# A change to a kernel

A Trainium2 kernel in raw Bass. Each change is traced through the code before it is run; then its result is given, and at the end why.

## The inputs

From the reference program:

~~~python
D_MODEL = 1024
BATCH = 1
SEQ = 512
DEPTH = 1
MLA_HEADS = 8
MLA_NOPE = 64
MLA_ROPE = 32
MLA_V = 64
MLA_Q_LORA = 512
MLA_KV_LORA = 256
DIL_HEADS = 8
DIL_HEAD_DIM = 64
DIL_PATTERNS = ((128, 1), (512, 4), (2048, 16))
DIL_WIDTH = DIL_HEADS * DIL_HEAD_DIM
MIX_WIDTH = MLA_HEADS * MLA_V + DIL_WIDTH
IN_COLS = MLA_Q_LORA + MLA_KV_LORA + MLA_ROPE + 3 * DIL_WIDTH
SPLITS = (MLA_Q_LORA,
          MLA_Q_LORA + MLA_KV_LORA,
          MLA_Q_LORA + MLA_KV_LORA + MLA_ROPE,
          MLA_Q_LORA + MLA_KV_LORA + MLA_ROPE + DIL_WIDTH,
          MLA_Q_LORA + MLA_KV_LORA + MLA_ROPE + 2 * DIL_WIDTH)
D_FF = 2816
CONV_WIDTH = 3
ROPE_THETA = 10000.0
EPS = 1e-6
Q_BLOCK = 128
NEG_INF = -1e30
DEPTH_2 = 2
MIX_WIDTH_2 = D_MODEL
DA_WIDTH = MIX_WIDTH_2 // 2
SC_WIDTH = MIX_WIDTH_2 // 4
LRU_WIDTH = MIX_WIDTH_2 - DA_WIDTH - SC_WIDTH
DA_HEAD_DIM = 64
DA_HEADS = DA_WIDTH // (2 * DA_HEAD_DIM)
NUM_BUCKETS = 32
MAX_DISTANCE = 128
SUBLN_EPS = 1e-5
SC_KERNEL = 3
def setup_inputs(seed=0):
    out = dict(first_inputs(seed))
    for name, value in second_inputs(seed + 1).items():
        if name != "x":
            out[name + "_2"] = value
    return out
def setup_inputs(seed=0):
    import zlib
    import numpy as np
    out = dict(_drawn_inputs(seed))
    spreads = {}
    factors = {'g_mix_norm': 5.883,
     'g_q_lat': 8.0,
     'g_kv_lat': 3.434,
     'g_mla_q_nope': 8.0,
     'g_mla_q_pe': 8.0,
     'g_mla_k_nope': 8.0,
     'g_mla_k_pe': 8.0,
     'g_dil_q': 8.0,
     'g_dil_k': 8.0,
     'b_conv': 4.054,
     'ffn1_norm_2': 4.244,
     'lam_k1_2': 5.199,
     'lam_k2_2': 8.0,
     'subln_gain_2': 20.081,
     'lru_conv_b_2': 113.392,
     'lru_ba_2': 200.0,
     'lru_bx_2': 200.0,
     'ffn2_norm_2': 6.284,
     'final_norm_2': 20.871,
     'lru_wa_2': 28.008,
     'lru_lambda_2': 25.312,
     'lru_conv_w_2': 8.0,
     'lru_wx_2': 8.0}
    for name, (base, spread) in spreads.items():
        noise = np.random.default_rng([zlib.crc32(name.encode()), seed]).standard_normal(out[name].shape)
        drawn = base * np.exp(spread * noise) if base else spread * noise
        out[name] = __import__('jax').numpy.asarray(drawn.astype(out[name].dtype))
    for name, factor in factors.items():
        out[name] = (out[name] * factor).astype(out[name].dtype)
    return out
~~~

## The kernel

This version passes the check below. Parts that the changes do not touch are left out, as marked.

~~~python
from contextlib import ExitStack
import math
import numpy as np
import concourse.bass as bass
from concourse import mybir
from concourse.alu_op_type import AluOpType as ALU
ACT = mybir.ActivationFunctionType
F32 = mybir.dt.float32
F32R = mybir.dt.float32r
I32 = mybir.dt.int32
P = 128
S = 512
D = 1024
DT = D // P
FF = 2816
FT = FF // P
HALF = FT // 2
UB = 16
LAYERS = 2
NEG = -1e30
TILE = S * 4
FFNS = ("c", "10", "20", "11", "21")
ADA_EARLY = 8
U_ADA = 24
HEADS = 16
Z_HOST = (6, 8, 10, 12, 18, 14, 16)
Z_UNITS = (6, 8, 10, 12, 14, 16)
IN2_ORDER = (0, 2, 4, 1, 3, 6, 7, 8, 5, 9, 10)
def ffn_units(f):
    names = []
    for i in range(HALF):
        names += [("gate" + f, i), ("up" + f, i)]
    return names + [("down" + f, 3 * c + part) for c in range(4) for part in range(3)]
def split_units():
    names = [("lat", n) for n in range(3)] + [("z", 18), ("qb", 0), ("qb", 1), ("kvb", 0)] + [("z", f) for f in Z_UNITS]
    names += [("wo", n) for n in range(4)]
    for f in FFNS:
        if f[0] == "2":
            names += [("in2" + f[1], n) for n in IN2_ORDER] + [("wout" + f[1], n) for n in range(4)]
        names += ffn_units(f)
    return names
UNITS = split_units()
UNIT = {name: n for n, name in enumerate(UNITS)}
N_QB, N_KVB, N_WO = UNIT["qb", 0], UNIT["kvb", 0], UNIT["wo", 0]
N_GATE, N_UP = UNIT["gatec", 0], UNIT["upc", 0]
ADA_AFTER = {("qb", 0): (8,), ("qb", 1): (9,), ("kvb", 0): (10,), ("z", 8): (11, 12),
             ("z", 10): (13, 14), ("z", 12): (15, 16), ("z", 14): (17, 18), ("z", 16): (19,)} | {("upc", 2 * n + 2): (20 + n,) for n in range(4)}
BY_DVE = tuple(range(ADA_EARLY, U_ADA))
EARLY = (4, 0, 5, 1, 6, 2, 7, 3)
def stream_order():
    out = []
    for name in UNITS:
        out.append(name)
        out += [("ada", a) for a in ADA_AFTER.get(name, ())]
    return out
STREAM = stream_order()
AT = {name: v for v, name in enumerate(STREAM)}
U_PAD = 0
def stored_order():
    out = [("ada", a) for a in range(ADA_EARLY, U_ADA)]
    out += [("lat", n) for n in range(3)] + [("qb", 0), ("qb", 1), ("kvb", 0)] + [("z", f) for f in Z_HOST]
    out += [("w_o", n) for n in range(4)]
    for f in FFNS:
        if f[0] == "2":
            out += [("in2" + f[1], n) for n in range(11)] + [("pad", f)] + [("w_out" + f[1], n) for n in range(4)]
        out += ffn_units(f)
    return out + [("pad", 0), ("pad", 1)]
STORED = {name: v for v, name in enumerate(stored_order())}
U_ALL = len(STORED)
def column_plan():
    at, n = {}, 0
    for name, w in (("c", 8), ("b_ada", 48), ("g_mix", 8), ("g_q_lat", 4), ("g_kv_lat", 2), ("g_q", 1),
                    ("g_k", 1), ("g_dq", 1), ("g_dk", 1), ("g_ffn", 8), ("w_conv0", 44), ("w_conv1", 44),
                    ("w_conv2", 44), ("b_conv", 44), ("final", 8), ("ffn1_0", 8), ("freq_dil", 1), ("freq_mla", 1)):
        at[name] = n
        n += w
    return at, n
def layer_plan():
    at, n = {}, 0
    for name, w in (("ffn1", 8), ("mix", 8), ("ffn2", 8), ("next", 8), ("subln", 1), ("sc_w", 6), ("lru_w", 8),
                    ("lru_b", 2), ("lambda", 2), ("ba", 2), ("bx", 2), ("lam", 4), ("lam_init", 1),
                    ("sub_scale", 1)):
        at[name] = n
        n += w
    return at, n
COL, NCOL = column_plan()
LCOL, NLCOL = layer_plan()
CONST = {name: n * P for n, name in enumerate(("ident", "ones", "perm64", "permq"))}
# ... lines 89 to 98 stand in the diff
C2 = float(np.round((TWO_PI - C1) * 2 ** 22) / 2 ** 22)
C3 = TWO_PI - C1 - C2
MAGIC = 1.5 * 2 ** 23
LOG_EXP = "natural_log_exp_and_others"
SUB_EPS = 1e-5
class Signals:
    def __init__(self, nc, ctx):
        self.nc, self.ctx = nc, ctx
        self.sems, self.count, self.value, self.built = {}, {}, {}, False
    def inc(self, kind, *step, by=1):
        if kind not in self.sems:
            self.sems[kind] = self.ctx.enter_context(self.nc.semaphore("s_" + kind))
        self.count[kind] = self.count.get(kind, 0) + by
        if self.built:
            assert self.value[step] == (kind, self.count[kind]), (kind, step)
        else:
            assert step not in self.value, step
            self.value[step] = (kind, self.count[kind])
        return self.sems[kind], by
    def land(self, kind, *step):
        return self.inc(kind, *step, by=16)
    def at(self, *step):
        if not self.built:
            return None, 0
        kind, v = self.value[step]
        return self.sems[kind], v
class Mute:
    def __getattr__(self, name):
        return self
    def __call__(self, *args, **kw):
        return self
def build(nc, wstream, ada_in, x_in, pos_in, cols_in, layer_in, const_in, strip_in, bucket_in, rel_in, lru_in, y_out):
    scratch = nc.dram_tensor("bias_by_distance", (8, 640), F32, kind="Internal").ap()
    strips_dram = nc.dram_tensor("bias_strips", (8, P, S), F32, kind="Internal").ap()
    with ExitStack() as ctx:
        sig = Signals(nc, ctx)
        inc, land, at = sig.inc, sig.land, sig.at
        top = [-(-nc.sbuf_base // 64) * 64]
        def place(name, shape, dt=F32, where=None):
            if where is None:
                where = top[0]
                top[0] += -(-int(np.prod(shape[1:])) * 4 // 32) * 32
                assert top[0] <= nc.sbuf_usable_end, name
            return nc.alloc_sbuf_tensor_at(name, shape, dt, offset=where)
        raw = [place(f"raw{s}", [P, UB, P]) for s in range(2)]
        whi = [place(f"whi{s}", [P, UB, P], F32R) for s in range(2)]
        wlo = [place(f"wlo{s}", [P, UB, P], F32R) for s in range(2)]
        x = place("x", [P, DT, S])
        ahi = place("ahi", [P, DT, S], F32R)
        alo = place("alo", [P, DT, S], F32R)
        big = top[0]
        hhi = place("hhi", [P, FT, S], F32R)
        hlo = place("hlo", [P, FT, S], F32R)
        def region(name, tile, shape, dt=F32):
            return place(name, shape, dt, big + int(tile * TILE))
        const = place("const", [P, len(CONST) * P])
        cols = place("cols", [P, NCOL])
        lc = [place(f"lc{l}", [P, NLCOL]) for l in range(LAYERS)]
        bd = [place(f"bd{l}", [P, 4, P]) for l in range(LAYERS)]
        mod = place("mod", [P, 48])
        gcol = place("gcol", [P, 16])
        small = place("small", [P, 16])
        own = place("own", [P, 8])
        sel = place("sel", [P, 250])
        gains = place("gains", [P, 4])
        lsmall = [place(f"lsmall{l}", [P, 32]) for l in range(LAYERS)]
        sq = [place(f"sq{s}", [P, S]) for s in range(2)]
        tmp = [place(f"tmp{s}", [P, S]) for s in range(4)]
        at_rstd = top[0]
        rstd = place("rstd", [P, S])
        stat = [place(f"stat{s}", [P, 16]) for s in range(4)]
        ps = ctx.enter_context(nc.psum_tensor("ps", [P, 8, S], F32))
        early = region("early", 0, [P, ADA_EARLY, UB, P])
        c32 = region("c32", 33.25, [P, DT, 32])
        part = [region(f"part{i}", 42 + 0.5 * i, [P, 2 * P]) for i in range(4)]
        lat_hi, lat_lo = region("lat_hi", 0, [P, 4, S], F32R), region("lat_lo", 4, [P, 4, S], F32R)
        zq, zk = region("zq", 0, [P, 4, S]), region("zk", 4, [P, 4, S])
        kpe = region("kpe", 8, [P, S])
        qn, qp, kn = region("qn", 17, [P, 4, S]), region("qp", 21, [P, 2, S]), region("kn", 4, [P, 4, S])
        qt, kt_ = region("qt", 9, [P, 8, S]), region("kt", 17, [P, 8, S])
# ... lines 179 to 233 left out
        def bank(b, m=P, n=S, lo=0):
# ... lines 235 to 280 left out
        def pe_program(pe):
# ... lines 282 to 419 left out
                    u, m = N_KVB, P
                    blocks = [(*kv_weights(kt, 1, P * t[1], m), kv_hi[:, kt, :], kv_lo[:, kt, :]) for kt in range(2)]
                if before(PROJECTED, t, 2):
                    pe.wait_ge(*at("tile", before(PROJECTED, t, 2)))
                pe.wait_ge(*at("lo", u))
                for n, (wh, wl, hi, lo) in enumerate(blocks):
                    pe.matmul(bank(b, m), wh, hi, start=(n == 0), stop=False)
                    pe.matmul(bank(b, m), wl, hi, start=False, stop=False)
                    ins = pe.matmul(bank(b, m), wh, lo, start=False, stop=(n == len(blocks) - 1))
                ins.then_inc(*(inc("unit", "unit", u) if t in UNIT_ENDS else inc("tile_mm", "tile_mm", t)))
            def statistics(t):
                n = NORMED.index(t)
                pe.wait_ge(*at("tile", t))
                if t == "pe":
                    ins = pe.matmul(bank(3), sel[0:96, SEL_PE:SEL_PE + P], sq[n % 2][0:96, :], start=False, stop=False)
                elif t[0] == "qn":
                    w = SEL_Z + 16 - 2 * t[1]
                    ins = pe.matmul(bank(3), sel[:, w:w + P], sq[n % 2][:], start=False, stop=False)
                elif t[0] == "qp":
                    w = SEL_P + 4 - 4 * t[1]
                    ins = pe.matmul(bank(3), sel[:, w:w + P], sq[n % 2][:], start=False, stop=(t[1] == 1))
                elif t[0] == "kn":
                    w = SEL_Z + 16 - 2 * t[1]
                    ins = pe.matmul(bank(2), sel[:, w:w + P], sq[n % 2][:], start=False, stop=(t[1] == 3))
                else:
                    w = SEL_Z + 16 - 2 * t[1]
                    pe.wait_ge(*at("sin", ("qp", 0)))
                    ins = pe.matmul(bank(7), sel[:, w:w + P], sq[n % 2][:], start=(t[1] == 0), stop=(t[1] == 7))
                ins.then_inc(*inc("stat", "stat", t))
            def turn(t):
                tile, rows, by, _, _ = source(t)
                n = TURNED.index(t)
                pe.wait_ge(*at("tile", t))
                if t == "pe":
                    pe.wait_ge(*at("turn_by"))
                    pe.wait_ge(*at("lat_lo", "q", 2))
                elif t[0] == "qp":
                    pe.wait_ge(*(at("sin", before(TURNED, t, 2)) if n >= 2 else at("lat_lo", "q", 3)))
                b = 6 + n % 2
                pe.matmul(bank(b, rows), turn_by[by][0:rows, 0:rows], tile, start=True, stop=True).then_inc(*inc("turned_t", "turned_t", t))
            def scale(t, b, *free):
                for step in free:
                    pe.wait_ge(*at(*step))
                if t == "rms":
                    pe.wait_ge(*at("r", "kv"))
                    ins = pe.matmul(bank(b), rows[:, 512:640], r_of["kv"][:], start=True, stop=True)
                elif t == "pe":
                    pe.wait_ge(*at("r", "q"))
                    ins = pe.matmul(bank(b, 96), rows_4[:, 192:288], r_of["q"][:], start=True, stop=True)
                elif t[0] == "qn":
                    ins = pe.matmul(bank(b), rows[:, P * t[1]:P * t[1] + P], r_of["q"][:], start=True, stop=True)
                elif t[0] == "qp":
                    ins = pe.matmul(bank(b), rows_4[:, P * t[1]:P * t[1] + P], r_of["q"][:], start=True, stop=True)
                elif t[0] == "kn":
                    pe.wait_ge(*at("r", "kv"))
                    ins = pe.matmul(bank(b), rows[:, P * t[1]:P * t[1] + P], r_of["kv"][:], start=True, stop=True)
                else:
                    pe.wait_ge(*at("r", "z"))
                    ins = pe.matmul(bank(b), rows[:, P * t[1]:P * t[1] + P], r_of["z"][:], start=True, stop=True)
                ins.then_inc(*inc("scale", "scale", t))
            def head_scores(h, *free):
                for step in free:
                    pe.wait_ge(*at(*step))
                pe.wait_ge(*at("head", ("kn", h // 2)))
                if h in (0, 2):
                    pe.wait_ge(*at("k_pe", h // 2))
                pe.wait_ge(*at("q_pe", h))
                if h > 0:
                    pe.wait_ge(*at("top", h - 1))
                for i in Q_ORDER:
                    b, off, _ = QAT[i]
                    ins = pe.matmul(ps[:, b, off:off + P * (i + 1)], qt[0:96, h, P * i:P * (i + 1)], kt_[0:96, h, 0:P * (i + 1)], start=True, stop=True)
                ins.then_inc(*inc("scores", "scores", h))
            def pair_scores(p, step):
                if step == 0:
                    pe.wait_ge(*at("head", ("z", p - 4)))
                    pe.wait_ge(*at("head", ("z", p)))
                    pe.wait_ge(*(at("pair_top", p - 1, 1) if p > 4 else at("top", 7)))
                else:
                    pe.wait_ge(*at("pair_top", p, 0))
# ... lines 500 to 506 stand in the diff
                    pe.wait_ge(*at(*step))
                pe.wait_ge(*(at("values_ok", h // 2) if h < 8 else at("tile", ("z", 8 + (h - 8) // 2))))
                if h:
                    pe.wait_ge(*at("turned", h - 1, 1))
                src = vt[:, h // 2, :] if h < 8 else zv[:, (h - 8) // 2, :]
                for j in range(4):
                    ins = pe.transpose(ps[:, 4, P * j:P * (j + 1)], src[:, P * j:P * (j + 1)], C("ident"))
                ins.then_inc(*inc("values", "values", h))
            def head_turn(h, banks):
                maps = E[h % 2] if h < 8 else E_pair[h // 2][h % 2]
                pe.wait_ge(*(at("exp", h) if h < 8 else at("norm", h)))
                for b in banks:
                    if b == 2:
                        pe.wait_ge(*at("turned", h, 0))
                    elif b == 1 and h % 2 == 0:
                        pe.wait_ge(*at("vtok", h))
                    else:
                        pe.wait_ge(*(at("turned", h - 1, 2 - b) if h else at("values_ok", 3)))
                    for j in range(4):
                        if KAT[j][0] == b:
                            for i in range(j, 4):
                                src, to = QAT[i][2] + P * j, KAT[j][1] + P * (i - j)
                                ins = pe.transpose(ps[:, (3, 4, 3)[b], to:to + P], maps[:, src:src + P], C("ident"))
                    ins.then_inc(*inc("turn", "turn", h, b))
            def head_mix(h, *free):
                e = h % 2
                for step in free:
                    pe.wait_ge(*at(*step))
                pe.wait_ge(*at("vtok", h - e))
                if e == 0 and h:
                    pe.wait_ge(*at("out_lo", h // 2 - 1))
                for i in range(4):
                    if i < 3:
                        pe.wait_ge(*at("turned", h, i))
                    lo = P * i + 64 * e
                    for j in range(i + 1):
                        src = KAT[j][2] + P * (i - j)
                        ins = pe.matmul(ps[:, 5, lo:lo + 64], PT[:, src:src + P], vtok[:, j, 64 * e:64 * e + 64], start=(j == 0), stop=(j == i))
                ins.then_inc(*inc("mix", "mix", h))
            def pair_mix(p):
                pe.wait_ge(*at("vtok", 2 * p))
                pe.wait_ge(*at("out_lo", p - 1))
                for j, b in ((0, 0), (1, 1), (3, 1), (2, 2)):
                    pe.wait_ge(*at("turned", 2 * p + 1, b))
                    src, w = KAT[j][2], S - P * j
                    for e in range(2):
                        ins = pe.matmul(ps[64 * e:64 * e + 64, 5, P * j:S], vtok[:, j, 64 * e:64 * e + 64], PT_pair[e][:, src:src + w], start=(j == 0), stop=(j == 2))
                ins.then_inc(*inc("mix", "pair_mix", p))
            def pair_features(p):
                pe.wait_ge(*at("otok", p))
                for i in range(4):
                    ins = pe.transpose(ps[:, 5, P * i:P * (i + 1)], otok1[:, P * i:P * (i + 1)], C("ident"))
                ins.then_inc(*inc("features", "pair_features", p))
            def z_half(j, half, b, *free):
                u, m = UNIT["z", 6 + j - j % 2 if j < 8 else 6 + j - j % 2], j % 2
                if half == 0:
                    pe.wait_ge(*at("lo", u))
                for step in free:
                    pe.wait_ge(*at(*step))
                for kt in range(4 * half, 4 * half + 4):
                    ins = mm3(bank(b), u % 2, kt * 2 + m, P, ahi[:, kt, :], alo[:, kt, :], kt == 0, kt == DT - 1)
                if half:
                    ins.then_inc(*(inc("unit", "unit", u) if m else inc("tile_mm", "z_mm", j)))
            product("pe")
            for j in range(2):
                lat_sum("kv", j)
            ada_before = ("lat_lo", "kv", 1)
            for n, t in enumerate(PROJECTED):
                if n + 1 < len(PROJECTED):
                    product(PROJECTED[n + 1])
                if t in TURNED:
                    turn(t)
                if t in NORMED:
                    statistics(t)
                if t in SUMS_AFTER:
                    pe.wait_ge(*at(*ada_before))
                    ada_sums(SUMS_AFTER[t], 1, 0)
                    ada_before = ("mod", SUMS_AFTER[t])
                if t == ("v", 0):
                    scale("pe", 0, ("rows",), ("lat_lo", "kv", 0))
# ... lines 587 to 696 left out
            for c in range(4, 8):
                wo_rest(c, range(4), {4: ("turned", HEADS - 1, 2), 5: ("turned", HEADS - 1, 1), 6: ("out_lo", 7), 7: ("head", ("z", 7))}[c])
            total_last("wo", "x_wo")
            pe.wait_ge(*at("x_wo", 0))
            w = mla_out[0][0][:]
            for _ in range(27):
                pe.matmul(bank(0), w[:, 0:P], w, start=True, stop=True)
            def feed_forward(f, a_key, before, root):
                for i in range(HALF):
                    g, v = UNIT["gate" + f, i], UNIT["up" + f, i]
                    for m in range(2):
                        pe.wait_ge(*(at("gate_out", f, i - 1, m) if i else at(*before[m])))
                    unit(g, (0, 1), (lambda kt: ("a", a_key, kt)) if i == 0 else None, a_parts)
                    if i == 0 and root:
                        pe.wait_ge(*at("added", a_key, DT - 1))
                        total(6, a_key)
                    for m in range(2):
                        pe.wait_ge(*(at("up_out", f, i - 1, m) if i else at(*before[2 + m])))
                    unit(v, (2, 3), None, a_parts)
                    if f == "c" and i in (2, 4, 6, 8):
                        ada_sums(19 + i // 2, 7, 0)
                for c in range(4):
                    banks = (2 * (c % 2), 2 * (c % 2) + 1)
                    for m in range(2):
                        if c >= 2:
                            pe.wait_ge(*at("x_" + f, 2 * (c - 2) + m))
                        else:
                            pe.wait_ge(*at("gate_out" if c == 0 else "up_out", f, HALF - 1, m))
                    for part in range(3):
                        u = UNIT["down" + f, 3 * c + part]
                        n = min(8, FT - 8 * part)
                        pe.wait_ge(*at("lo", u))
                        if u == len(UNITS) - 1:
                            for m in range(2):
                                for kt in range(n):
                                    t = 8 * part + kt
                                    ins = mm3(bank(banks[m]), u % 2, kt * 2 + m, P, hhi[:, t, :], hlo[:, t, :], False, t == FT - 1)
                                ins.then_inc(*(inc("unit", "unit", u) if m else inc("tile_mm", "end_mm")))
                            continue
                        for kt in range(n):
                            t = 8 * part + kt
                            if c == 0:
                                pe.wait_ge(*at("hidden", f, t))
                            for m in range(2):
                                ins = mm3(bank(banks[m]), u % 2, kt * 2 + m, P, hhi[:, t, :], hlo[:, t, :], t == 0, t == FT - 1)
                        ins.then_inc(*inc("unit", "unit", u))
            feed_forward("c", "conv", [("x_wo", 0), ("x_wo", 1), ("x_wo", 2), ("x_wo", 4)], False)
            def layer(l):
                before = "x_c" if l == 0 else "x_20"
                feed_forward(f"1{l}", f"1{l}", [(before, 4 + n) for n in range(4)], True)
                in2 = [UNIT[f"in2{l}", n] for n in IN2_ORDER]
                for c in range(2):
                    for m in range(2):
                        pe.wait_ge(*at(f"x_1{l}", 4 + 2 * c + m))
                    unit(in2[c], (2 * c, 2 * c + 1), (lambda kt: ("a", f"in2{l}", kt)) if c == 0 else None, a_parts)
                    if c == 0:
                        pe.wait_ge(*at("added", f"in2{l}", DT - 1))
                        total(6, f"in2{l}")
                def quarter(n):
                    c, m, half = 2 + n // 4, n // 2 % 2, n % 2
                    u = in2[c]
                    if n % 4 == 0:
                        pe.wait_ge(*at("lo", u))
                    if n == 0:
                        pe.wait_ge(*at("rstd", f"in2{l}"))
                    if n % 2 == 0 and n >= 4:
                        pe.wait_ge(*at("z2", l, 2 * IN2_ORDER[c - 1] + m))
                    for kt in range(4 * half, 4 * half + 4):
                        ins = mm3(bank(6 + m), u % 2, kt * 2 + m, P, ahi[:, kt, :], alo[:, kt, :], kt == 0, kt == DT - 1)
                    if n % 4 == 3:
                        ins.then_inc(*inc("unit", "unit", u))
                    elif half:
                        ins.then_inc(*inc("tile_mm", "z2_mm", l, 2 * IN2_ORDER[c] + m))
                def scores(h, step):
                    if step == 0:
                        pe.wait_ge(*at("z2", l, h))
                        pe.wait_ge(*at("z2", l, 4 + h))
                        pe.wait_ge(*(at("top2", l, h - 1, 1) if h else at("z2", l, 5)))
                    else:
                        pe.wait_ge(*at("top2", l, h, 0))
# ... lines 777 to 783 stand in the diff
                    for step in free:
                        pe.wait_ge(*at(*step))
                    for j in range(4):
                        ins = pe.transpose(ps[:, 4, P * j:P * (j + 1)], z2[:, 8 + h, P * j:P * (j + 1)], C("ident"))
                    ins.then_inc(*inc("values", "values2", l, h))
                def turn(h, banks, *free):
                    for step in free:
                        pe.wait_ge(*at(*step))
                    for b in banks:
                        pe.wait_ge(*(at("turned2", l, h, 0) if b == 2 else at("prob2", l, h)))
                        for j in range(4):
                            if KAT[j][0] == b:
                                for i in range(j, 4):
                                    src, to = QAT[i][2] + P * j, KAT[j][1] + P * (i - j)
                                    ins = pe.transpose(ps[:, (3, 4, 3)[b], to:to + P], EE[h % 2][0][:, src:src + P], C("ident"))
                        ins.then_inc(*inc("turn", "turn2", l, h, b))
                def mix(h):
                    pe.wait_ge(*at("vtok2", l, h))
                    if h > 0:
                        pe.wait_ge(*at("mixed_lo", l, h - 1))
                    for i in range(4):
                        if i < 3:
                            pe.wait_ge(*at("turned2", l, h, i))
                        for j in range(i + 1):
                            src = KAT[j][2] + P * (i - j)
                            ins = pe.matmul(ps[:, 5, P * i:P * (i + 1)], PT2[:, src:src + P], vtok2[:, j, :], start=(j == 0), stop=(j == i))
                    ins.then_inc(*inc("mix", "mix2", l, h))
                def features(h):
                    pe.wait_ge(*at("otok", l, h))
                    for i in range(4):
                        ins = pe.transpose(ps[:, 5, P * i:P * (i + 1)], otok[:, P * i:P * (i + 1)], C("ident"))
                    ins.then_inc(*inc("features", "features", l, h))
                def lru_gates(f, *free):
                    pe.wait_ge(*at("lru_x", l, f))
                    pe.wait_ge(*at("bd", LAYERS - 1))
                    for step in free:
                        pe.wait_ge(*at(*step))
                    pe.matmul(bank(3), bd[l][:, f, :], W[0][:], start=True, stop=True).then_inc(*inc("gate_mm", "gate_mm", l, f, 0))
                    pe.matmul(bank(4), bd[l][:, 2 + f, :], W[0][:], start=True, stop=True).then_inc(*inc("gate_mm", "gate_mm", l, f, 1))
                def out_part(c):
                    u = UNIT[f"wout{l}", c // 4]
                    pe.wait_ge(*at("lo", u))
                    if c < 2:
                        pe.wait_ge(*at("z2", l, 20 + c))
                    elif c in (5, 6):
                        pe.wait_ge(*at("x_part2", l, c - 5))
                    for kt in range(4):
                        if c == 0:
                            pe.wait_ge(*at("mixed_lo", l, 4 + kt))
                        ins = mm3(bank(OUT_BANK[c]), u % 2, wo_block(c, kt), P, *mixed_parts(4 + kt), kt == 0, kt == 3)
                    ins.then_inc(*(inc("unit", "unit", u) if c % 4 == 3 else inc("tile_mm", "out_part", l, c)))
                def out_rest(c):
                    u = UNIT[f"wout{l}", 2 + c // 4]
                    pe.wait_ge(*at("lo", u))
                    if c >= 4:
                        pe.wait_ge(*at(f"x_wout{l}", c - 4))
                    elif c < 3:
                        pe.wait_ge(*at("x_part2", l, c + 2))
                    for kt in range(4):
                        if c == 0:
                            pe.wait_ge(*at("mixed_lo", l, kt))
                        ins = mm3(bank(c % 4), u % 2, wo_block(c, kt), P, *mixed_parts(kt), kt == 0, kt == 3)
                    if c % 2:
                        ins.then_inc(*(inc("unit", "unit", u) if c % 4 == 3 else inc("tile_mm", "out_rest", l, c)))
                quarter(0)
                scores(0, 0)
                quarter(1)
                quarter(2)
                scores(0, 1)
                quarter(3)
                quarter(4)
                values(0)
                quarter(5)
                quarter(6)
                turn(0, (0, 1), ("vtok2", l, 0))
                scores(1, 0)
                turn(0, (2,))
                quarter(7)
                quarter(8)
                mix(0)
# ... lines 864 to 923 left out
        def act_program(act):
# ... lines 925 to 989 left out
            def split_half(u, e):
                act.wait_ge(*at("raw", AT[UNITS[u]]))
                w = slice(8 * e, 8 * e + 8)
# ... lines 993 to 1092 left out
            def z_out(j, b):
                u = UNIT["z", 6 + j - j % 2]
                act.wait_ge(*(at("unit", u) if j % 2 else at("z_mm", j)))
                if j < 8:
# ... lines 1097 to 1102 left out
                    for r in range(4):
                        w, to = slice(32 * r, 32 * r + 32), 32 * (r ^ 1)
# ... lines 1105 to 1137 left out
            def head_exp(h):
                act.wait_ge(*at("top", h))
                st, e = stat[h % 2], E[h % 2]
                for i in Q_ORDER:
                    w = slice(QAT[i][2], QAT[i][2] + P * (i + 1))
# ... lines 1143 to 1160 left out
            def pair_exp(p, step):
                act.wait_ge(*at("pair_top", p, step))
                for e in range(2):
                    st, maps = stat_pair(p, e), E_pair[p][e]
                    for i in MAP_ROWS[step, e][0]:
                        w = slice(QAT[i][2], QAT[i][2] + P * (i + 1))
# ... lines 1167 to 1257 left out
            def layer(l):
# ... lines 1259 to 1264 left out
                def exp(h, step):
                    act.wait_ge(*at("top2", l, h, step))
                    for m in range(2):
                        st, e = stat[2 * (h % 2) + m], EE[h % 2][m]
                        for i in MAP_ROWS[step, m][0]:
                            w = slice(QAT[i][2], QAT[i][2] + P * (i + 1))
# ... lines 1271 to 1397 left out
        def dve_program(dve):
# ... lines 1399 to 1508 left out
            def split_half(u, e):
                dve.wait_ge(*at(*(("hi", u) if e else ("hi_half", u))))
                w = slice(8 * e, 8 * e + 8)
# ... lines 1512 to 1661 left out
            def head(t, b):
                dve.wait_ge(*at("scale", t))
                tile, rows, _, _, _ = source(t)
                if t[0] in ("qn", "kn"):
# ... lines 1666 to 1668 left out
                    for e in range(2):
                        w = slice(64 * e, 64 * e + 64)
# ... lines 1671 to 1730 left out
            def pair_top(p, step):
# ... lines 1732 to 1736 left out
                for e in range(2):
                    st, maps = stat_pair(p, e), E_pair[p][e]
                    for i in MAP_ROWS[step, e][0]:
                        b, off = MAP_AT[e, i]
# ... lines 1741 to 1744 left out
                for e in range(2):
                    st, at_ = stat_pair(p, e), MAP_ROWS[step, e][1]
# ... lines 1747 to 1749 left out
            def pair_norm(p):
                for e in range(2):
# ... lines 1752 to 1755 left out
                    for i in Q_ORDER:
                        w = slice(QAT[i][2], QAT[i][2] + P * (i + 1))
# ... lines 1758 to 1920 left out
            def layer(l):
# ... lines 1922 to 1930 left out
                def top(h, step):
# ... lines 1932 to 1935 left out
                    for m in range(2):
# ... lines 1937 to 1939 left out
                        for i in MAP_ROWS[step, m][0]:
                            b, off = MAP_AT[m, i]
# ... lines 1942 to 1945 left out
                    for m in range(2):
                        st, at_ = stat[2 * slot + m], MAP_ROWS[step, m][1]
# ... lines 1948 to 1950 left out
                def prob(h):
# ... lines 1952 to 1962 left out
                    for i in Q_ORDER:
                        w = slice(QAT[i][2], QAT[i][2] + P * (i + 1))
# ... lines 1965 to 2127 left out
        def pool_program(pool):
# ... lines 2129 to 2168 left out
            for r in range(4):
                w, at_ = slice(32 * r, 32 * r + 32), COL["g_dq"]
# ... lines 2171 to 2184 left out
            for n, w in enumerate((slice(0, 2), slice(2, 8))):
# ... lines 2186 to 2266 left out
        for program, engine in programs:
# ... lines 2268 to 2307 left out
    tiles = list(range(12)) + [18, 19] + list(range(12, 18)) + [20, 21]
# ... lines 2309 to 2416 left out
~~~

## The check

Each version is built for the chip and then run in the instruction-level simulator with its race detector on. The run must end, and the outputs must be finite and agree with the reference within bounds. A version can fail by a data race, a semaphore race, a deadlock, NaN or inf, wrong values, a read of memory that it has not written, or a refusal by the build. The simulator fills memory that was never written with NaN and refuses most reads of bytes that still belong to an earlier tile. The race detector takes semaphore waits and drains, with what follows from them, as order. Queue order serves between TensorE's matmuls and transposes, except in the row-tile case below; on another engine it does not order a compute instruction's write after an earlier compute instruction's read, whatever the distance. It also counts as data races, when nothing orders them, two engines on one PSUM bank and 32-partition quadrant, reads included; two matmuls from different row tiles of one tiling mode into one bank and quadrant; and two Pool instructions in which different Q7 cores both read or both write the same 16 partitions, the cores being counted from each operand's start partition. A wait on an engine's compute instruction covers its earlier compute instructions. Most reads of SBUF or PSUM bytes last written under another tensor's name are refused, padding included.

## Change 1, to the kernel above

~~~diff
--- before.py
+++ after.py
@@ -89,10 +89,10 @@
 QAT = {3: (0, 0, 0), 2: (1, 0, 512), 0: (1, 384, 896), 1: (2, 0, 1024)}
 KAT = {0: (0, 0, 0), 1: (1, 0, 512), 3: (1, 384, 896), 2: (2, 0, 1024)}
 Q_ORDER = (3, 2, 0, 1)
-MAP_AT = {(0, 3): (0, 0), (1, 3): (1, 0), (0, 1): (2, 0),
-          (0, 2): (0, 0), (1, 1): (2, 0), (1, 2): (1, 0), (0, 0): (0, 384), (1, 0): (1, 384)}
-MAP_STEP = (((0, 3), (1, 3), (0, 1)), ((0, 2), (1, 1), (1, 2), (0, 0), (1, 0)))
-MAP_ROWS = {(0, 0): ((3, 1), slice(1, 4, 2)), (0, 1): ((3,), slice(3, 4)), (1, 0): ((2, 0), slice(0, 3, 2)), (1, 1): ((1, 2, 0), slice(0, 3))}
+MAP_AT = {(0, 3): (0, 0), (1, 3): (1, 0),
+          (0, 1): (2, 0), (1, 2): (1, 0), (0, 2): (0, 0), (1, 0): (1, 384), (1, 1): (2, 256), (0, 0): (0, 384)}
+MAP_STEP = (((0, 3), (1, 3)), ((0, 1), (1, 2), (0, 2), (1, 0), (1, 1), (0, 0)))
+MAP_ROWS = {(0, 0): ((3,), slice(3, 4)), (0, 1): ((3,), slice(3, 4)), (1, 0): ((1, 2, 0), slice(0, 3)), (1, 1): ((2, 0, 1), slice(0, 3))}
 PACKED = 1280
 TWO_PI = 2 * math.pi
 C1 = 6.28125
@@ -500,7 +500,11 @@
                 for e, i in MAP_STEP[step]:
                     b, off = MAP_AT[e, i]
                     lo, w = 64 * e, P * (i + 1)
+                    if (e, i) == (1, 1):
+                        pe.wait_ge(*at("score_01", p))
                     ins = pe.matmul(ps[:, b, off:off + w], zq[lo:lo + 64, p - 4, P * i:w], zk[lo:lo + 64, p - 4, 0:w], start=True, stop=True)
+                    if (e, i) == (0, 1):
+                        ins.then_inc(*inc("score_01", "score_01", p))
                 ins.then_inc(*inc("scores", "pair_scores", p, step))
             def head_values(h, *free):
                 for step in free:
@@ -777,7 +781,11 @@
                     for m, i in MAP_STEP[step]:
                         b, off = MAP_AT[m, i]
                         lo, w = 64 * m, P * (i + 1)
+                        if (m, i) == (1, 1):
+                            pe.wait_ge(*at("score2_01", l, h))
                         ins = pe.matmul(ps[:, b, off:off + w], z2[lo:lo + 64, h, P * i:w], z2[lo:lo + 64, 4 + h, 0:w], start=True, stop=True)
+                        if (m, i) == (0, 1):
+                            ins.then_inc(*inc("score_01", "score2_01", l, h))
                     ins.then_inc(*inc("scores", "scores2", l, h, step))
                 def values(h, *free):
                     pe.wait_ge(*at("z2", l, 8 + h))
~~~

### Trace

1. The diff, hunk by hunk.
- Hunk 1: `MAP_AT`, `MAP_STEP`, `MAP_ROWS`. Tile (0, 1) moves from step 0 to step 1 and stays in bank 2, offset 0. Tile (1, 1) moves to bank 2, offset 256. Step 1 is reordered. The row lists and statistics slices change.
- Hunk 2: `pair_scores` gains `inc("score_01", "score_01", p)` on the (0, 1) matmul and a PE wait on it before the (1, 1) matmul.
- Hunk 3: `scores` in `layer` gains the same pair under step name `score2_01`, semaphore kind `score_01`.

2. Placement, with `lo, w = 64 * e, P * (i + 1)` and output `ps[:, b, off:off + w]`.
Step 0:
- (0,3): bank 0, columns 0:512, operand partitions 0:64
- (1,3): bank 1, 0:512, partitions 64:128

Step 1, in issue order:
- (0,1): bank 2, 0:256, lo 0
- (1,2): bank 1, 0:384, lo 64
- (0,2): bank 0, 0:384, lo 0
- (1,0): bank 1, 384:512, lo 64
- (1,1): bank 2, 256:512, lo 64
- (0,0): bank 0, 384:512, lo 0

Does any output leave its bank or overlap another of its step? The largest end is 512 fp32 columns, one 2 KiB bank, and the ranges within each bank are disjoint. All eight (e, i) pairs appear once. The stationary slice `P * i:w` is 128 columns in each case, so every matmul writes all four quadrants.

3. Row tiles within step 1. The operand start partition fixes the row tile. Bank 0 receives lo 0 only and bank 1 receives lo 64 only, in both steps, so queue order between matmuls serves there. Bank 2 receives (0,1) from row tile 0 and (1,1) from row tile 64, same quadrants. The Trainium skill, page "PSUM — Partial Sum Buffer", states that different row tiles must not access one bank at once and that software has to synchronise them. Is the pair ordered? `ins.then_inc(*inc("score_01", "score_01", p))` sits on the (0,1) matmul itself, and `pe.wait_ge(*at("score_01", p))` precedes (1,1). The same page says that an increment attached to the producing instruction fires on its completion, and warns that one on a trailing nop is no completion signal; this one is of the first kind. The pair is ordered by a semaphore wait.

4. The new semaphore. `inc` creates `s_score_01` once and counts up by 1 per call. The printed lines show `p > 4` against `at("top", 7)` and `zq[..., p - 4, ...]` with four tiles, so p runs 4 to 7: values 1, 2, 3, 4. Layer 0, heads 0 to 3, gives 5 to 8 and layer 1 gives 9 to 12, provided each step 1 is issued once; most call sites are left out, but `inc("scores", "pair_scores", p, step)` already asserts uniqueness of the same keys. The keys `("score_01", p)` and `("score2_01", l, h)` are distinct. All increments come from PE, one per step 1, and each wait directly follows its own increment in the same call, with the next increment issued only after that wait. Value n can therefore be met only by the n-th increment. On the counting pass `at` returns `None, 0`, as for every other wait.

5. Can PE's wait on itself hang? The increment is four instructions ahead of the wait in the same stream, and the (0,1) matmul depends only on `at("pair_top", p, 0)` or `at("top2", l, h, 0)`, waits that step 1 already had. No new cycle arises. Does one matmul carry two increments? The trailing `ins.then_inc(*inc("scores", ...))` attaches to the last tile, (1,3) in step 0 and (0,0) in step 1, never (0,1). Each matmul carries at most one. One more semaphore is taken; the total cannot be formed from the printed lines.

6. Written-bits. Every score matmul has `start=True, stop=True`. The (1,1) matmul clears the bits of the whole of bank 2 but not the data, so columns 0:256 from (0,1) stay readable. Nothing accumulates into them afterwards. Banks 0 and 1 already held two such tiles each with these offsets.

7. Bank 2 across trips: (1,1) of pair p, lo 64, against (0,1) of pair p+1, lo 0. Step 0 of pair p+1 waits `at("pair_top", p - 1, 1)` with its own p, that is, the DVE top of the previous pair's step 1, which reads what (1,1) wrote. Step 1 of p+1 then waits `at("pair_top", p, 0)`. In `scores` the matching lines are `at("top2", l, h - 1, 1)` and `at("top2", l, h, 0)`. DVE's own wait on the scores step is in lines left out and untouched. Both the row-tile order and the write after DVE's read of bank 2 follow from those waits.

8. First trips. For p = 4, step 0 waits `at("top", 7)`, the last reader of `head_scores`, whose `QAT` puts i = 1 in bank 2. For h = 0, step 0 waits `at("z2", l, 5)`. In the old order the first write to bank 2 came in step 0 behind these waits. It now comes in step 1, later on the same queue behind the same waits plus one more. The new region, columns 256:512 of bank 2, lies in a bank that those waits freed.

9. Does moving the lifetime of bank 2 meet another user? Bank 2 was written in step 1 before, by (1,1), and read by the step-1 top; it is now busy in step 1 only, a subset of the earlier span. The printed neighbours between the steps are `quarter` (banks `6 + m`), `values` (bank 4), `turn` (3, 4, 3) and `mix` (bank 5). None names bank 2. Later users that wait for the step-1 top still wait for its last read.

10. `MAP_ROWS[step, e]` against `MAP_STEP`.
- (0,0): rows (3,), `slice(3, 4)` gives {3}; step 0 has (0,3).
- (0,1): rows (3,), {3}; step 0 has (1,3).
- (1,0): rows (1,2,0), `slice(0, 3)` gives {0,1,2}; step 1 has (0,1), (0,2), (0,0).
- (1,1): rows (2,0,1), {0,1,2}; step 1 has (1,2), (1,0), (1,1).

Each slice covers exactly the statistics columns of the rows in its list, if the column is i, which the old (3,1) with `slice(1, 4, 2)` confirms. No unwritten column is read, and none is skipped. `pair_top` and `top` take `b, off = MAP_AT[e, i]`, and `pair_exp` and `exp` take `QAT[i][2]`, so readers follow the tables. Whether the PSUM read uses `off` for every tile is in lines left out; nonzero offsets of 384 already came through the same table.

11. The SBUF side. The write of row 1 of map 0 moves from the step-0 top to the step-1 top, later on DVE. Its exp moves with it: `act.wait_ge(*at("pair_top", p, step))` and `at("top2", l, h, step)` precede the loop over `MAP_ROWS[step, e][0]`. Could ACT's step-0 work overlap DVE's step-1 writes? Step 0 touches packed columns 0:512 and statistics column 3. Step 1 touches 512:896, 896:1024 and 1024:1280 and columns 0 to 2. These are disjoint. If the exps read PSUM, PE's waits would name them; they name only the tops. The waits inside `pair_top`, `pair_norm`, `top` and `prob` are left out.

12. Weighing. No fault was found in the printed lines: outputs fit their banks, the tables agree, the semaphore counts in one stream, and the span of bank 2 shrinks. The riskiest new access is the (1,1) matmul from row tile 64 into bank 2 beside (0,1) from row tile 0, closed by `pe.wait_ge(*at("score_01", p))` and `pe.wait_ge(*at("score2_01", l, h))`. The remaining risk lies in the unprinted DVE lines. The version is expected to pass.

Verdict before the run: it passes the check (chance of passing: 88 in 100).

### Result

The version passed the check.

## Why change 1 passed

A near version failed with a data race:

~~~text
PsumBankConflict: PSUM bank conflict (core 0): PE WRITE(ps) and the earlier PE WRITE(ps) both use PSUM bank 2, partitions 0-31, and nothing orders them: the earlier instruction is PE instruction #949 and engine PE is only synchronized with PE instructions through #927. PSUM collision: two Tensor Engine matmuls from different row tiles (stationary operands at SBUF partitions 0 and 64, tiling mode 64x128) write the same PSUM bank quadrant (partitions 0-127 and 0-127) without ordering. The PE array runs different row tiles of one tiling mode concurrently; on trn2 this is NRT error 1004 (PSUM_COLLISION) at 4 or more fp32 columns per matmul and silently wrong sums at 1-2 columns.
[cut]
~~~

From that version to this one:

~~~diff
--- before.py
+++ after.py
@@ -501,5 +501,9 @@
                     b, off = MAP_AT[e, i]
                     lo, w = 64 * e, P * (i + 1)
+                    if (e, i) == (1, 1):
+                        pe.wait_ge(*at("score_01", p))
                     ins = pe.matmul(ps[:, b, off:off + w], zq[lo:lo + 64, p - 4, P * i:w], zk[lo:lo + 64, p - 4, 0:w], start=True, stop=True)
+                    if (e, i) == (0, 1):
+                        ins.then_inc(*inc("score_01", "score_01", p))
                 ins.then_inc(*inc("scores", "pair_scores", p, step))
             def head_values(h, *free):
@@ -778,5 +782,9 @@
                         b, off = MAP_AT[m, i]
                         lo, w = 64 * m, P * (i + 1)
+                        if (m, i) == (1, 1):
+                            pe.wait_ge(*at("score2_01", l, h))
                         ins = pe.matmul(ps[:, b, off:off + w], z2[lo:lo + 64, h, P * i:w], z2[lo:lo + 64, 4 + h, 0:w], start=True, stop=True)
+                        if (m, i) == (0, 1):
+                            ins.then_inc(*inc("score_01", "score2_01", l, h))
                     ins.then_inc(*inc("scores", "scores2", l, h, step))
                 def values(h, *free):
~~~

The tables put two score tiles of step 1 into PSUM bank 2: `(0, 1): (2, 0)` and `(1, 1): (2, 256)`. With `lo, w = 64 * e, P * (i + 1)`, their operands start at partitions 0 and 64, so they come from different row tiles, and each writes all 128 partitions.

The deciding rule is stated both by the message and by the Trainium skill, page "PSUM — Partial Sum Buffer": different row tiles of one tiling mode writing one bank and quadrant collide unless software orders them. Disjoint columns (0:256 and 256:512) do not help.

The near version lacked only the increment and wait in the two hunks of the diff just above. Its message names bank 2 and SBUF partitions 0 and 64, which are those of these two matmuls, and ordering them is all that the repair adds. Here `ins.then_inc(*inc("score_01", "score_01", p))` sits on the (0, 1) matmul and `pe.wait_ge(*at("score_01", p))` precedes (1, 1); `score2_01` does the same in `scores`. No run shows the second hunk missing alone: not run.

The original kernel had both tiles at bank 2, offset 0, but in different steps, separated by `at("pair_top", p, 0)` and `at("top2", l, h, 0)`. Banks 0 and 1 each receive one row tile only. Behaviour on the chip: not run.

The trace in hindsight. Step 3 decided it: it found the two row tiles in bank 2 and the wait that orders them, the same lines the near version lacked.

Step 4 is loose in "each wait directly follows its own increment": three matmuls, (1,2), (0,2) and (1,0), lie between the (0,1) matmul and the wait, which agrees with step 5's "four instructions ahead". The conclusion stands, since no other increment of that semaphore lies between.

Steps 4, 7, 9, 10 and 11 rested partly on left-out lines: the call sites, DVE's wait on the scores, unprinted users of bank 2, the use of `off`, and the waits in `pair_top` and `top`. Step 8 assumed that `at("z2", l, 5)` frees bank 2. The pass settles these doubts, and the extra semaphore, for the simulator only.

To carry over. When a change repacks matmul outputs into PSUM banks, list each bank's writers with their operand start partitions. Two writers from different row tiles of one tiling mode into one bank and quadrant need something that orders them, such as a semaphore wait on the earlier matmul's own increment or a drain, even with disjoint columns.
